# A change to a kernel

A Trainium2 kernel in raw Bass. Each change is traced through the code before it is run; then its result is given, and at the end why.

## The inputs

From the reference program:

~~~python
D_MODEL = 1024
BATCH = 1
SEQ = 512
DEPTH = 1
DEC_BATCH = 8
DEC_SEQ = 4
PAST_LEN = 4096
PAGE_SIZE = 128
N_BRANCH = 4
BRANCH_W = D_MODEL // N_BRANCH
GDN_H = 4
GDN_DK = 64
GDN_DV = BRANCH_W // GDN_H
HG_H = 4
HG_DK = 64
HG_DV = BRANCH_W // HG_H
SSD_H = 8
SSD_P = BRANCH_W // SSD_H
SSD_N = 64
SSD_G = 2
ML_H = 4
ML_DK = 64
ML_DV = BRANCH_W // ML_H
CONV_K = 4
CHUNK = 64
D_FF = -(-8 * D_MODEL // (3 * 256)) * 256
EPS = 1e-6
NEG = -1e30
GDN_CONV_W = 2 * GDN_H * GDN_DK + GDN_H * GDN_DV
SSD_CONV_W = SSD_H * SSD_P + 2 * SSD_G * SSD_N
IN_SPLITS = (GDN_CONV_W, GDN_H * GDN_DV, GDN_H, GDN_H,
             HG_H * HG_DK, HG_H * HG_DK, HG_H * HG_DV, HG_H * HG_DV,
             SSD_H * SSD_P, SSD_CONV_W, SSD_H,
             ML_H * ML_DK, ML_H * ML_DK, ML_H * ML_DV, ML_H * ML_DV, ML_H, ML_H,
             N_BRANCH * D_MODEL)
kernel_name = 'hybrid_gdn_hgrn2_ssd_mlstm_step'
~~~

The reference program's inputs, by name, type and shape:

~~~text
x_prompt: float32 [1, 512, 1024]
x_sample: float32 [8, 4, 1024]
c_prompt: float32 [1, 1024]
c_sample: float32 [8, 1024]
state_gdn: float32 [1, 8, 4, 64, 64]
state_gdn_conv: float32 [1, 8, 3, 768]
state_hgrn: float32 [1, 8, 4, 64, 64]
state_ssd: float32 [1, 8, 8, 64, 32]
state_ssd_conv: float32 [1, 8, 3, 512]
state_mlstm_c: float32 [1, 8, 4, 64, 64]
state_mlstm_n: float32 [1, 8, 4, 64]
state_mlstm_m: float32 [1, 8, 4]
ada_w: float32 [1, 1024, 6144]
ada_b: float32 [1, 6144]
norm1_w: float32 [1, 1024]
norm2_w: float32 [1, 1024]
w_in: float32 [1, 1024, 7960]
gdn_conv_w: float32 [1, 4, 768]
gdn_conv_b: float32 [1, 768]
gdn_a_log: float32 [1, 4]
gdn_dt_bias: float32 [1, 4]
gdn_norm_w: float32 [1, 64]
hg_lb_logits: float32 [1, 256]
hg_norm_w: float32 [1, 64]
ssd_conv_w: float32 [1, 4, 512]
ssd_conv_b: float32 [1, 512]
ssd_a_log: float32 [1, 8]
ssd_dt_bias: float32 [1, 8]
ssd_d: float32 [1, 8]
ssd_norm_w: float32 [1, 256]
ml_b_i: float32 [1, 4]
ml_b_f: float32 [1, 4]
ml_norm_w: float32 [1, 64]
w_branch: float32 [1, 4, 256, 1024]
w_out: float32 [1, 1024, 1024]
ffn_w_in: float32 [1, 1024, 5632]
ffn_w_out: float32 [1, 2816, 1024]
final_norm_w: float32 [1024]
~~~

## The kernel

This version passes the check below. Parts that the changes do not touch are left out, as marked.

~~~python
from contextlib import ExitStack
import numpy as np
import concourse.bass as bass
from concourse import mybir
F32 = mybir.dt.float32
F32R = mybir.dt.float32r
U32 = mybir.dt.uint32
ALU = mybir.AluOpType
ACT = mybir.ActivationFunctionType
AX = mybir.AxisListType
P = 128
D = 1024
KD = D // P
T = 512
B0, C0, SCR = 5120, 8704, 11264
NB, ND = 8, 4
NS = NB * ND
TA = T + NS
HN = TA // 2
NT = T // P
FF = 2816
KF = FF // P
DK = 64
EPS = 1e-6
BIG = 1e30
R = 4
# ... lines 27 to 34 stand in the diff
BR = [GV, GV + 1, HI, HI + 1, SX, SX + 1, MV, MV + 1]
CONV_G, CONV_S = [0, 1, 2, 3, 4, 5], [18, 19, 20, 21]
R_G, R_S, R_M, NR, R_I, R_B = 4, 32, 64, 96, 96, 100
T_G, T_S, T_M, NCOL = 0, 4, 12, 16
LEVELS = [1, 2, 4, 8, 16, 32]
Y_BANK = [6, 0, 2, 6, 0]
MERGED, MERGED_HI = [0, 1, 2, 3, 6, 7, 8, 9], [14, 15, 16, 17, 28, 29, 4, 5]
GBUF = [10, 11, 24, 25, 20, 21]
Z_TILES = [2 * g + c for g in Z_ORDER for c in range(2)]
LAG = 8
PIECE = KF // 2 * P
M_GATE = len(Z_TILES)
M_WOUT = M_GATE + 4 * KD
M_FFA = M_WOUT + KD
M_FFB = M_FFA + 2 * KF
K_ID, K_B64, K_ONE, K_NEGS, K_RST, K_OWN, K_SGN, K_SUM = 0, 128, 256, 384, 416, 960, 968, 969
K_M64, K_NEG64, K_ID64, K_N = 978, 1362, 1426, 1490
V_ADAB, V_N1, V_N2, V_NF, V_GCW, V_GCB, V_SCW, V_SCB, V_1 = 0, 48, 56, 64, 72, 96, 102, 118, 122
V_SN, V_GN, V_HN, V_MN, V_2 = 122, 124, 125, 126, 127
def host_constants():
    c = np.zeros((P, K_N), np.float32)
    i = np.arange(P)
    c[:, K_ID:K_ID + P] = np.eye(P)
    c[:, K_B64:K_B64 + P] = i[:, None] // DK == i[None] // DK
    c[:, K_ONE:K_ONE + P] = 1
    m, l = i[:, None], i[None]
    for n, s in enumerate(LEVELS):
        c[:, K_M64 + n * DK:K_M64 + (n + 1) * DK] = ((m % DK // (2 * s) == l // (2 * s)) & (m % (2 * s) < s) & (l % (2 * s) >= s))[:, :DK]
    c[:, K_NEG64:K_NEG64 + DK] = np.where(m % DK <= l[:, :DK], 0, -BIG)
    c[:, K_ID64:K_ID64 + DK] = m % DK == l[:, :DK]
    m, l = m[:NS], l[:, :NS]
    c[:NS, K_NEGS:K_NEGS + NS] = np.where((m <= l) & (m // ND == l // ND), 0, -BIG)
    reset = np.ones(TA)
    reset[0:T:DK] = 0
    reset[T::ND] = 0
    c[:, K_RST:K_RST + TA] = reset
    c[:NS, K_OWN:K_OWN + NB] = i[:NS, None] // ND == np.arange(NB)
# ... lines 72 to 152 left out
SEQUENCE += [("mix", _n) for _n in range(EARLY)]
for _n in range(8):
    SEQUENCE += [("ada", _n), ("turn", _n)]
SEQUENCE += [("mix", _n) for _n in range(EARLY, 2 * len(MIX_ORDER))]
# ... lines 157 to 169 left out
def units_through(f):
    return TILE_DONE[2 * MIX_ORDER.index(f // 2) + f % 2]
NEEDS = {
# ... lines 173 to 192 left out
SAMPLE_COSTS = {"g_tokens": 0.9, "g_scale": 1.3, "g_bcast": 0.4, "g_diff": 0.7, "g_decay": 0.34, "g_kk": 0.5, "g_lower": 1.0,
                "g_first": 0.4, "g_t1": 0.3, "g_x": 0.5, "g_xc": 0.3, "g_y": 0.5, "g_upd": 0.8, "g_qk": 0.5, "g_aq": 0.3,
                "g_sk": 0.5, "g_skc": 0.25, "g_u": 2.2, "g_uc": 0.5, "g_ut": 0.4, "g_utc": 3.3, "g_out": 2.2, "g_outc": 0.6,
                "g_state": 2.0, "g_statec": 3.4, "h_qk": 0.4, "h_diag": 0.6, "h_dec": 0.5, "h_sc": 0.42, "h_add": 1.0,
                "h_kd": 0.6, "h_tok": 0.5, "h_tokc": 0.6, "h_out": 2.2, "h_outc": 3.2, "h_state": 2.0, "h_statec": 3.4,
# ... lines 198 to 208 left out
def shared_order(chains):
# ... lines 210 to 215 left out
    split, stage_ = 1, 0
    for e in range(2):
        when[("lo", 0, e)] = 0.0
    left = {c: sum(cost(name, eng, t) + 0.1 for t, name, eng in stages) for c, stages in chains.items()}
    while unit < UNITS or any(at[c] < len(chains[c]) for c in chains):
        best = None
        for c in chains:
            if at[c] >= len(chains[c]):
                continue
            t, name, eng = chains[c][at[c]]
            needs = [when.get(("x", n[1]) if n[0] == "x" else n) for n in NEEDS.get((c, t, name), [])]
            if None in needs:
                continue
            start = max([free[eng], ready[c]] + needs)
            rank = start - WEIGHT * left[c]
            if best is None or rank < best_rank - 1e-9:
                best, best_rank = (start, c, t, name, eng), rank
        if evac:
            start = max(free["act"], evac[0][0])
            if best is None or start <= best[0]:
                best = (start, "x", evac[0][1], "read", "act")
        late, freed = when.get(("s", NT, "s_statec")), when.get(("x", ADA_READ[6]))
        late = max(late, freed + LOADED) if late is not None and freed is not None else None
        if split < (EARLY if late is None else len(mix_tiles)):
            e, side = stage_ // 2, stage_ % 2
            need = ("hi", split, e) if side else ("half", split - 1, e)
            if need in when:
                eng = "dve" if side else "act"
                start = max(free[eng], when[need], late if split >= EARLY else 0.0)
                if best is None or start <= best[0]:
                    best = (start, "x", split, ("lo" if side else "hi") + str(e), eng)
        if unit < UNITS:
            kind, v = SEQUENCE[unit]
            bank = part_ % 2 if kind == "mix" else 0 if kind == "ada" else 1
            needs = [("x", BANK_FREE[(unit, bank)])] if BANK_FREE[(unit, bank)] else []
            if kind == "turn":
# ... lines 252 to 257 stand in the diff
            start = max([free["pe"]] + [when.get(n, 0.0) for n in needs] + ([late + 4.0] if behind and late else []))
            if filler and known:
                for c in chains:
                    if at[c] < len(chains[c]):
                        t, name, eng = chains[c][at[c]]
                        begin = max(free[eng], ready[c]) + (0.0 if eng == "pe" else cost(name, eng, t) + 0.1)
                        if begin < start + FILL:
                            known = False
            if known and (best is None or start < best[0]):
                best = (start, "x", unit, f"part{part_}", "pe")
        start, c, t, name, eng = best
        if c == "x" and name == "read":
            free[eng] = start + 0.5
            when[("x", t + 1)] = free[eng]
            evac.pop(0)
        elif c == "x" and eng != "pe":
            free[eng] = start + 0.7
            when[(name[:2], split, stage_ // 2)] = free[eng] + 0.1
            stage_ += 1
            if stage_ == 4:
                split, stage_ = split + 1, 0
        elif c == "x":
            kind, v = SEQUENCE[t]
            free[eng] = start + {"mix": 1.55, "ada": 0.9, "turn": 0.9}[kind]
            if kind == "mix" and part_ % 2:
                when[("half", v, part_ // 2)] = free[eng] + 0.1
            if (unit, part_) in RESULT:
                evac.append((free[eng] + 0.1, RESULT[(unit, part_)]))
            part_ += 1
            if part_ == PARTS[kind]:
                unit, part_ = unit + 1, 0
        else:
            free[eng] = start + cost(name, eng, t)
            ready[c] = free[eng] + 0.1
            when[(c, t, name)] = ready[c]
            at[c] += 1
            left[c] -= cost(name, eng, t) + 0.1
        out.append((c, t, name, eng))
    while evac:
        out.append(("x", evac.pop(0)[1], "read", "act"))
    return out
def trunk(nc, A, O):
    ctx = ExitStack()
    with ctx:
# ... lines 302 to 306 left out
        ps = ctx.enter_context(nc.psum_tensor("ps", [P, 8, 512], F32))
# ... lines 308 to 332 left out
        twice = [("ring", [P, R, SLOT]),
# ... lines 334 to 336 left out
                 ("high", [P, KD, TA])]
        guards = [nc.sbuf_tensor(name, shape, F32) for name, shape in twice]
        ring, hT, pj, scr, _ = (g.__enter__() for g in guards)
# ... lines 340 to 349 left out
        Q_s, Q_g, Q_h, Q_c = (pj[:, f:f + 2, :].rearrange("k a n -> k (a n)")[:, 0:1024].rearrange("k (p b v) -> k p b v", p=2, b=NB)
                              for f in (SZ, GZ, HG, SB))
# ... lines 352 to 387 left out
        gates = [pj[:, f, :] for f in GBUF] + [Er[:, :], Vr[:, :]]
        def piece(m):
            if m < M_GATE:
                n, e = first["z"] + m // 2, m % 2
                return n, ring[:, n % R, :].rearrange("p (k c) -> p k c", k=KD)[:, :, e * P:(e + 1) * P]
            if m < M_WOUT:
                n, e = first["gate"] + (m - M_GATE) // 2, m % 2
# ... lines 395 to 416 left out
        d_q = {n: sem(f"d_q_{n}") for n in ("gdn", "hgrn", "ssd", "mlstm")}
# ... lines 418 to 420 left out
        w_split_hi, w_split = sem("w_split_hi"), sem("w_split")
        w_done = sem("w_done")
        gate_read = sem("gate_read")
# ... lines 424 to 426 left out
        z_ready = sem("z_ready")
        q_out = {n: sem(f"q_out_{n}") for n in ("ssd", "gdn", "hgrn", "mlstm")}
# ... lines 429 to 448 left out
        gdn = Chain(gdn_s, [s for t in (PRE, *PAIRS) for s in gdn_stages(t)])
        hgrn = Chain(hgrn_s, [s for t in (PRE, *PAIRS) for s in hgrn_stages(t)])
# ... lines 451 to 458 left out
        phases = [("ada1", 8), ("window", len(MIX_ORDER) + 16), ("z", len(Z_ORDER)), ("gate", 16), ("wout", 4), ("ffa", 22), ("ffb", 16)]
# ... lines 460 to 463 left out
        counts = dict(phases)
        window, last_unit, load_of = [("ada1", n) for n in range(8)], {}, {}
        for u, (kind, v) in enumerate(SEQUENCE):
            if kind == "mix" and v % 2 == 0:
                load_of[("mixer", v // 2)] = len(window)
                window.append(("mixer", v // 2))
            if kind == "mix":
                last_unit[("mixer", v // 2)] = RESULT[(u, 3)]
            if kind == "ada":
                for e in range(2):
                    load_of[("ada2", 2 * v + e)] = len(window)
                    window.append(("ada2", 2 * v + e))
# ... lines 476 to 484 left out
        def _(sp):
# ... lines 486 to 492 left out
            def load(kind, slot, idx):
                full = ring[:, slot, :]
                if kind in ("ada1", "ada2", "mixer", "z", "wout"):
                    src = kp({"ada1": "ada_w", "ada2": "ada_w", "mixer": "w_in", "z": "w_in", "wout": "w_out"}[kind])
                    if kind in ("mixer", "z"):
                        c0 = GROUP_COLS[(MIX_ORDER if kind == "mixer" else Z_ORDER)[idx]]
# ... lines 499 to 507 left out
                        sp.dma_start(dst[:, :, e, :], kp("w_in")[:, :, c0:c0 + P]).then_inc(w_in_slot[slot], 16)
                elif kind == "ffa":
                    dst = full.rearrange("p (k e c) -> p k e c", k=KD, e=2)
                    for e in range(2):
                        sp.dma_start(dst[:, :, e, :], kp("ffn_w_in")[:, :, bass.ds(idx * P + e * FF, P)]).then_inc(w_in_slot[slot], 16)
                else:
                    dst = full[:, 0:11 * P].rearrange("p (k c) -> p k c", c=P)
                    e, d = idx
                    for k0, k1 in ((0, 6), (6, 11)):
                        sp.dma_start(dst[:, k0:k1, :], kp("ffn_w_out")[:, 11 * e + k0:11 * e + k1, bass.ds(d * P, P)]).then_inc(w_in_slot[slot], 16)
            def vectors():
                rows = lambda a, n: A[a].rearrange("o (r c) -> (o r) c", c=P)
                for name, at, n in (("ada_b", V_ADAB, 48), ("norm1_w", V_N1, 8), ("norm2_w", V_N2, 8),
                                    ("gdn_conv_b", V_GCB, 6), ("ssd_conv_b", V_SCB, 4)):
                    sp.dma_start(vrow[at:at + n, 0, :], rows(name, n)).then_inc(d_vec, 16)
                sp.dma_start(vrow[V_NF:V_NF + 8, 0, :], A["final_norm_w"].rearrange("(r c) -> r c", c=P)).then_inc(d_vec, 16)
                sp.dma_start(vrow[V_GCW:V_GCW + 24, 0, :], A["gdn_conv_w"].rearrange("o k (r c) -> (o k r) c", c=P)).then_inc(d_vec, 16)
                sp.dma_start(vrow[V_SCW:V_SCW + 16, 0, :], A["ssd_conv_w"].rearrange("o k (r c) -> (o k r) c", c=P)).then_inc(d_vec, 16)
                sp.dma_start(vrow[0:2, 1, :], rows("ssd_norm_w", 2)).then_inc(d_vec, 16)
                for n, name in enumerate(("gdn_norm_w", "hg_norm_w", "ml_norm_w")):
                    for h in range(2):
                        sp.dma_start(vrow[2 + n:3 + n, 1, h * DK:(h + 1) * DK], A[name]).then_inc(d_vec, 16)
                sp.dma_start(hrow[0:1, 256:264], A["ssd_d"]).then_inc(d_vec, 16)
                sp.dma_start(hrow[0:1, 0:256], A["hg_lb_logits"]).then_inc(d_vec, 16)
            def slot_of(kind, idx):
                return (first[kind] + idx) % R
            for idx in range(counts["ada1"]):
                if idx == R:
                    vectors()
                if idx >= R:
                    sp.wait_ge(w_used, idx - R + 1)
                load("ada1", slot_of("ada1", idx), idx)
            sp.wait_ge(zeroed, 1)
            for at, c0, w in ((R_G, C_GA, 4), (R_S, C_DT, 8), (R_M, C_MF, 4), (R_B, C_GB, 4), (R_I, C_MI, 4)):
                sp.dma_start(wsm[:, :, at:at + w], kp("w_in")[:, :, c0:c0 + w]).then_inc(d_wsm, 16)
            for at, name, c in ((R_G, "gdn_dt_bias", 0), (R_S, "ssd_dt_bias", 0), (R_M, "ml_b_f", 0),
                                (R_G, "gdn_a_log", 1), (R_S, "ssd_a_log", 1), (R_M, "ml_b_i", 2)):
# ... lines 545 to 551 stand in the diff
                if held == "ada1":
                    sp.wait_ge(w_used, hidx + 1)
                else:
                    sp.wait_ge(x_done, last_unit[(held, hidx)] + 1)
                load(kind, n % R, idx)
                if n == 11:
                    pre.after(sp, 0, "xc7")
                    sp.dma_start(x_out, part(0, KD * TA)).then_inc(d_xout, 16)
                    sp.dma_start(s_hist[0:3 * NB, :], A["state_ssd_conv"][0].rearrange("b k c -> (b k) c")).then_inc(d_hist, 16)
                    pre.after(sp, 0, "norm1")
                    sp.wait_ge(d_xout, 16)
                    sp.dma_start(g_hist[0:3 * NB, :], A["state_gdn_conv"][0].rearrange("b k c -> (b k) c")).then_inc(d_hist, 16)
                if n == 14:
                    for p in range(2):
                        for q in range(2):
                            at, h = slice(q * DK, (q + 1) * DK), 2 * p + q
                            for Qx, name, d in ((Q_g, "state_gdn", "gdn"), (Q_h, "state_hgrn", "hgrn")):
                                sp.dma_start(Qx[at, p], A[name][0, :, h].rearrange("b k v -> k b v")).then_inc(d_q[d], 16)
                            sp.dma_start(Q_n[at, p, :], A["state_mlstm_n"][0, :, h].rearrange("b k -> k b")).then_inc(d_q["mlstm"], 16)
                    for g in range(2):
                        for j in range(4):
                            sp.dma_start(Qs(Q_s)[g * DK:(g + 1) * DK, j], A["state_ssd"][0, :, 4 * g + j].rearrange("b n v -> n b v")).then_inc(d_q["ssd"], 16)
            rest.after(sp, NT, "s_statec")
            for p in range(2):
                for q in range(2):
                    sp.dma_start(Q_c[q * DK:(q + 1) * DK, p], A["state_mlstm_c"][0, :, 2 * p + q].rearrange("b k v -> k b v")).then_inc(d_q["mlstm"], 16)
            stored_at = [0]
            def store(dst, src):
                sp.dma_start(dst, src).then_inc(stored, 16)
                stored_at[0] += 16
            def heads(dst, S):
                for p in range(2):
                    for q in range(2):
                        store(dst[2 * p + q], S[q * DK:(q + 1) * DK, p])
            def qheads(dst, S, name):
                for p in range(2):
                    for q in range(2):
                        sp.dma_start(dst[:, 2 * p + q].rearrange("b k v -> k b v"), S[q * DK:(q + 1) * DK, p]).then_inc(q_out[name], 16)
            def lift_weights(d):
                if d >= 2:
                    sp.wait_ge(lin_done, 4 * (d - 1))
                sp.dma_start(wb_slot[d % 2], A["w_branch"][0].rearrange("n (k p) c -> p (n k) c", p=P)[:, :, d * P:(d + 1) * P]).then_inc(d_wb[d % 2], 16)
            for g in range(2):
                for j in range(4):
                    sp.dma_start(O[13][0, :, 4 * g + j].rearrange("b n v -> n b v"), Qs(Q_s)[g * DK:(g + 1) * DK, j]).then_inc(q_out["ssd"], 16)
                    store(O[5][0, 0, 4 * g + j], S_s[g * DK:(g + 1) * DK, j])
            gdn.after(sp, NT, "g_statec")
            qheads(O[10][0], Q_g, "gdn")
# ... lines 600 to 609 stand in the diff
                    lift_weights(0)
                    rest.after(sp, NT, "m_normc")
                    lift_weights(1)
                    qheads(O[15][0], Q_c, "mlstm")
                if idx in (2, 3, 4):
                    out, S = ((4, S_h), (2, S_g), (7, S_c))[idx - 2]
                    if idx == 3:
                        gdn.after(sp, PAIRS[-1], "g_outc11")
                    heads(O[out][0, 0], S)
                if idx in (5, 6):
                    p = idx - 5
                    for q in range(2):
                        store(O[16][0, :, 2 * p + q].rearrange("b k -> k b"), Q_n[q * DK:(q + 1) * DK, p, :])
                        store(O[8][0, 0, 2 * p + q].unsqueeze(1), S_n[q * DK:(q + 1) * DK, p, 0:1])
                if idx == 7:
                    store(O[9][0].rearrange("o h -> h o"), MTr[R_M:R_M + 4, T - 1:T])
                    store(O[17][0].rearrange("b h -> h b"), MTr[R_M:R_M + 4, T + ND - 1:TA:ND])
                    sp.dma_start(part(0, KD * TA), x_out).then_inc(d_xin, 16)
                if idx >= 8 and idx % 2 == 0:
                    lift_weights(idx // 2 - 2)
            for idx in range(R):
                sp.wait_ge(w_split, M_GATE + 2 * (counts["gate"] - R + idx) + 2)
                load("wout", slot_of("wout", idx), idx)
                if idx % 2 == 0:
                    lift_weights(6 + idx // 2)
            for idx in range(R):
                sp.wait_ge(w_split, M_WOUT + 2 * idx + 2)
                load("ffa", slot_of("ffa", idx), idx)
            with sp.Fori(0, 4) as i:
                for r in range(R):
                    sp.wait_ge(w_split, i * (2 * R) + (M_FFA + 2 * r + 2))
                    load("ffa", slot_of("ffa", r), i * R + (R + r))
            for idx in range(5 * R, counts["ffa"]):
                sp.wait_ge(w_split, M_FFA + 2 * (idx - R) + 2)
                load("ffa", slot_of("ffa", idx), idx)
            for idx in range(R):
                sp.wait_ge(w_split, M_FFB - 2 * (R - idx) + 2)
                load("ffb", slot_of("ffb", idx), (idx % 2, idx // 2))
            with sp.Fori(0, 3) as i:
                for r in range(R):
                    sp.wait_ge(w_split, i * R + (M_FFB + r + 1))
# ... lines 651 to 657 left out
            for name, n in (("ssd", 8), ("gdn", 4), ("hgrn", 4), ("mlstm", 4)):
                sp.wait_ge(q_out[name], 16 * n)
# ... lines 660 to 679 left out
        def _(pe):
# ... lines 681 to 697 left out
            for d in range(KD):
# ... lines 699 to 705 left out
                for h in range(2):
                    last = mm(ps[:, 4 + h, 0:HN], ones, hT[:, d, h * HN:(h + 1) * HN], d == 0, d == KD - 1)
# ... lines 708 to 715 left out
            def sum_squares(d, n):
                pe.wait_ge(squared, n + d + 1)
                for h in range(2):
                    last = mm(ps[:, 4 + h, 0:HN], ones, pair_buf[d % 2][:, h * HN:(h + 1) * HN], d == 0, d == KD - 1)
# ... lines 720 to 724 left out
            def unit_part(u, part_):
# ... lines 726 to 729 left out
                if kind == "mix":
# ... lines 731 to 734 left out
                    for k in range(4 * e, 4 * e + 4):
                        if v == 0 and h == 0:
                            pe.wait_ge(h_split, k + 2)
                        c = slice(h * HN, (h + 1) * HN)
                        last = three(ps[:, bank, 0:HN], wh[:, k % 4, :], wl[:, k % 4, :], h_hi[:, k, c], h_lo[:, k, c], k == 0, k == KD - 1)
# ... lines 740 to 858 left out
            def gdn_pe():
# ... lines 860 to 864 left out
                for n in range(4):
                    gdn.begin(pe, PRE, f"g_l2_{n}")
                    for h in range(2):
                        last = mm(ps[:, 4 + h, 0:HN], b64, part(544 * n, TA)[:, h * HN:(h + 1) * HN])
# ... lines 869 to 1126 left out
            def rest_pe():
                rest.begin(pe, PRE, "s_w")
                pe.wait_ge(h_split, KD + 1)
                for h in range(2):
                    c = slice(h * HN, (h + 1) * HN)
                    for k in range(KD):
                        last = three(ps[:, 2 + h, 0:HN], wsm_hi[:, k, :], wsm_lo[:, k, :], h_hi[:, k, c], h_lo[:, k, c], k == 0, k == KD - 1)
# ... lines 1134 to 1148 left out
                for t in range(NT + 1):
# ... lines 1150 to 1161 left out
                    for r in blocks_of(t):
                        for g in range(2):
                            mm(ps[r, 2 + g, 0:l], pj[half(g), SB, tok(r)], pj[half(g), SC, tok(r)])
                    tr(ps[0:w, 2, 128:256], pj[:, SB, c])
# ... lines 1166 to 1202 left out
                    pe.wait_ge(d_q["ssd"], 128)
# ... lines 1204 to 1222 left out
                for t in range(NT + 1):
# ... lines 1224 to 1257 left out
                    else:
                        rest.begin(pe, t, "m_out")
                        pe.wait_ge(d_q["mlstm"], 128)
# ... lines 1261 to 1286 left out
            def product(m, bank, hi, lo, start=True, stop=True, at=None, tiles_split=None, tiles=act_split):
                pe.wait_ge(w_split, (m if at is None else at) + 1)
                wh, wl = parts(m)
                n = len(hi)
                for k in range(n):
                    if tiles_split is not None:
                        pe.wait_ge(tiles, tiles_split + k + 1)
                    for h in range(2):
                        c = slice(h * HN, (h + 1) * HN)
                        o = ps[:, bank + h, 0:HN]
# ... lines 1297 to 1299 left out
                last.then_inc(w_done, 1)
            h_parts = [h_hi[:, k, :] for k in range(KD)], [h_lo[:, k, :] for k in range(KD)]
            for k in range(M_WOUT + LAG):
                if k < M_WOUT:
                    if k >= 2:
                        pe.wait_ge(gate_read, k - 1)
                    product(k, 2 * (k % 2), *h_parts)
                if 2 <= k < 6:
                    n = k - 2
                    mid.begin(pe, 0, f"o_ss{n}")
                    for f in range(2):
                        for h in range(2):
                            last = mm(ps[:, 4 + 2 * f + h, 0:HN], ones if n == 2 else b64, rms[n][f][:, h * HN:(h + 1) * HN])
                    last.then_inc(mid_s, 1)
                if k >= M_GATE + LAG:
                    j = k - M_GATE - LAG
# ... lines 1316 to 1322 left out
                    for h in range(2):
                        for kk in range(2):
                            last = mm(ps[:, 4 + 2 * (j % 2) + h, 0:HN], wb_slot[d % 2][:, 2 * n + kk, :],
                                      pj[:, BR[2 * n + kk], h * HN:(h + 1) * HN], kk == 0, kk == 1)
# ... lines 1327 to 1347 left out
            pe.wait_ge(w_split, M_FFA + 2)
            for k in range(KD):
                pe.wait_ge(act_split, KD + 2 + k)
                for e in range(2):
                    wh, wl = parts(M_FFA + e)
                    for h in range(2):
                        c = slice(h * HN, (h + 1) * HN)
                        last = three(ps[:, 4 * e + h, 0:HN], wh[:, k, :], wl[:, k, :], h_hi[:, k, c], h_lo[:, k, c], k == 0, k == KD - 1)
                    if k == KD - 1:
                        last.then_inc(w_done, 1)
# ... lines 1358 to 1400 left out
        def _(act):
            pre.begin(act, 0, "silc")
            act.wait_ge(d_c, 32)
            act.activation(ctok(pj)[0:NB + 1, :], ctok(pj)[0:NB + 1, :], ACT.Silu).then_inc(pre_s, 1)
            def ada_out(b):
                act.activation(ada_rows[:, b * 512:(b + 1) * 512], ps[:, (2, 3, 6, 7)[b], :], ACT.Copy)
            for d in range(KD):
# ... lines 1408 to 1410 left out
                pre.begin(act, 0, f"xc{d}")
                act.activation(xT0[:, d, 0:T], ps[:, 0, :], ACT.Copy)
                act.activation(xT0[:, d, T:TA], ps[:, 1, 0:NS], ACT.Copy)
                act.drain().then_inc(pre_s, 1)
            act.wait_ge(w_used, KD)
            ada_out(3)
            def rsqrt(chain, name, dst, src, scale):
                chain.begin(act, 0, name)
                act.wait_ge(zeroed, 2)
                act.activation(dst, src, ACT.Ln, scale=scale, bias=colp[:, 3:4])
                act.drain()
                act.activation(dst, dst, ACT.Exp, scale=-0.5)
                act.drain().then_inc(chain.sem, 1)
            two = lambda b: b.rearrange("p (h n) -> p h n", h=2)
            rsqrt(pre, "rs1", two(rstd[:, :]), ps[:, 4:6, 0:HN], 1.0 / D)
            def weights_high(i, e):
                raw, _ = mix_weights(i, e)
                n = load_of[("mixer", i // 2)]
                landed(act, n % R, n)
                if i and e == 0:
                    act.wait_ge(x_half, i)
                elif i:
                    act.wait_ge(x_done, TILE_DONE[i - 1])
                act.activation(mix_hi(e), raw, ACT.Copy).then_inc(x_split_hi, 1)
            for e in range(2):
                weights_high(0, e)
            pre.begin(act, 0, "norm1")
            act.wait_ge(normed, 1)
            act.activation(h_hi[:, :, T:TA], hT[:, :, T:TA], ACT.Copy).then_inc(h_split_hi, 1)
            for k in range(KD):
                act.wait_ge(normed, k + 2)
                act.activation(h_hi[:, k, 0:T], hT[:, k, 0:T], ACT.Identity, bias=mod[:, k, 0:1]).then_inc(h_split_hi, 1)
            act.drain().then_inc(pre_s, 1)
            def read_group(g):
                act.wait_ge(x_done, g + 1)
                u, part_ = READ_OF[g]
# ... lines 1447 to 1454 stand in the diff
                else:
                    c0 = 16 + 4 * v
                    act.activation(mod[:, c0:c0 + 4, :].rearrange("p c b -> p (c b)"), ps[:, 1, 0:36], ACT.Copy).then_inc(x_read, 1)
            def gdn_act():
                for n, f in enumerate(CONV_G):
                    gdn.begin(act, PRE, f"g_silu{n}")
                    act.activation(pj[:, f, :], g_acc[:, 544 * (n % 2):544 * (n % 2 + 1)], ACT.Silu).then_inc(gdn_s, 1)
                    yield
                for n in range(4):
                    gdn.begin(act, PRE, f"g_l2r{n}")
                    x = part(2176 + 544 * n, TA)
                    act.activation(two(x), ps[:, 4:6, 0:HN], ACT.Ln, bias=colp[:, 3:4])
                    act.drain()
                    act.activation(x, x, ACT.Exp, scale=-0.5).then_inc(gdn_s, 1)
                    yield
                for t in PAIRS:
                    w, n4 = (P, 512) if t < NT else (NS, 4 * NS)
                    gdn.begin(act, t, "g_decay")
                    act.activation(gD[0:w, 0:n4], gD[0:w, 0:n4], ACT.Exp).then_inc(gdn_s, 1)
                    yield
                    gdn.begin(act, t, "g_t1")
                    act.activation(gT[0:w, 0:n4], ps[0:w, 4, 0:n4], ACT.Copy).then_inc(gdn_s, 1)
                    yield
                    for n in levels_of(t)[1:]:
                        gdn.begin(act, t, f"g_xc{n}")
                        act.activation(gX[0:w, 0:n4], ps[0:w, 4, 0:n4], ACT.Copy).then_inc(gdn_s, 1)
                        yield
                    gdn.begin(act, t, "g_skc")
                    if t < NT:
                        act.activation(g_w[:, 0:256], ps[:, 4, P:P + 256], ACT.Copy)
                        act.activation(g_sk.rearrange("k (j b x) -> k b j x", j=2, b=2),
                                       ps[:, 4:6, :].rearrange("k b (a x) -> k b a x", x=P)[:, :, 0:4:3, :], ACT.Copy)
                        act.drain().then_inc(gdn_s, 1)
                    else:
                        act.activation(g_sk[:, 0:2 * w], ps[:, 4, 0:2 * w], ACT.Copy).then_inc(gdn_s, 1)
                    yield
            def hgrn_act():
# ... lines 1492 to 1502 left out
                for m in range(2):
                    act.activation(pj[:, HQ + m, :], pj[:, HQ + m, :], ACT.Silu)
# ... lines 1505 to 1527 left out
            def rest_act():
                rest.begin(act, PRE, "s_whi")
                act.wait_ge(d_wsm, 80)
                act.activation(wsm_hi, wsm, ACT.Copy).then_inc(rest_s, 1)
# ... lines 1532 to 1535 left out
                act.activation(two(Vr[0:32, :]), ps[R_I:P, 2:4, 0:HN], ACT.Sigmoid)
# ... lines 1537 to 1540 left out
                act.drain()
                act.activation(ln, e, ACT.Ln, bias=1.0)
                act.drain().then_inc(rest_s, 1)
                yield
                rest.begin(act, PRE, "s_rexp")
                act.activation(Er[0:NR, :], Er[0:NR, :], ACT.Exp)
                act.activation(RK(scr), RK(scr), ACT.Exp)
                act.activation(Vr[R_M:NR, :], MTr[R_M:NR, :], ACT.Exp, scale=-1.0)
                act.drain().then_inc(rest_s, 1)
                yield
                for n, f in enumerate(CONV_S):
                    rest.begin(act, PRE, f"s_silu{n}")
                    act.activation(pj[:, f, :], s_acc[:, 544 * (n % 2):544 * (n % 2 + 1)], ACT.Silu).then_inc(rest_s, 1)
                    yield
                for name, n in (("s_decay", 8), ("m_decay", 4)):
                    for t in range(NT + 1):
                        w, l = (P, DK) if t < NT else (NS, NS)
                        rest.begin(act, t, name)
                        act.activation(bD[0:w, 0:n * l], bD[0:w, 0:n * l], ACT.Exp).then_inc(rest_s, 1)
                        yield
            gens = {"g": gdn_act(), "h": hgrn_act(), "s": rest_act()}
            for chain, t, name, engine in order:
                if engine == "act" and chain == "x" and name == "read":
                    read_group(t)
                elif engine == "act" and chain == "x":
                    weights_high(t, int(name[-1]))
                elif engine == "act":
                    next(gens[chain])
            def high(m, at=None, n_at=None):
                n, src = piece(m)
                landed(act, n % R, n if n_at is None else n_at)
                if m >= 2:
                    act.wait_ge(w_done, (m if at is None else at) + (-1))
                hi, _ = parts(m)
                act.activation(hi, src, ACT.Copy).then_inc(w_split_hi, 1)
            rest.after(act, NT, "m_normc")
# ... lines 1577 to 1586 stand in the diff
                    act.wait_ge(lin_read, k - len(gates) + 1)
                act.activation(two(gates[k % len(gates)]), ps[:, 2 * (k % 2):2 * (k % 2) + 2, 0:HN], ACT.Sigmoid).then_inc(gate_read, 1)
# ... lines 1589 to 1606 stand in the diff
                        act.activation(two(rms[n][f]), ps[:, 4 + 2 * f:6 + 2 * f, 0:HN], ACT.Ln,
                                       scale=1.0 / (P if n == 2 else DK), bias=colp[:, 3:4])
                    act.drain().then_inc(mid_s, 1)
                    for f in range(2):
# ... lines 1611 to 1626 stand in the diff
            for d in range((4 * KD - 4 - LAG) // 4, 6):
                merged_high(d)
            act.wait_ge(lin_done, 4 * KD - 3)
            merged_high(6)
            merged_high(7)
            for j in range(KD):
                high(M_WOUT + j + 2)
            rsqrt(mid, "rs2", two(rstd[:, :]), ps[:, 4:6, 0:HN], 1.0 / D)
            act.wait_ge(normed, KD + 2)
            act.activation(h_hi[:, :, T:TA], hT[:, :, T:TA], ACT.Copy).then_inc(high_done, 1)
            for k in range(KD):
                act.wait_ge(normed, KD + k + 3)
                act.activation(h_hi[:, k, 0:T], hT[:, k, 0:T], ACT.Identity, bias=mod[:, 24 + k, 0:1]).then_inc(high_done, 1)
            def ff_act(i, r, last=False):
                e = r % 2
                m = M_FFA + 2 * ((r + 1) % R) if not last else M_FFB
                for q in range(2):
                    at = i * 2 + (M_FFA + 2 + q)
                    high(m + q, at=at, n_at=i + (first["ffa"] + 1) if not last else None)
                    if q == 0:
                        act.wait_ge(w_done, i * 2 + (M_FFA + 1))
                        act.wait_ge(lin_read, i + (4 * KD - 1))
                        act.activation(two(pair_buf[e][:, :]), ps[:, 2 * e:2 * e + 2, 0:HN], ACT.Silu).then_inc(tile_read, 1)
            with act.Fori(0, KF // R) as i:
                for r in range(R):
                    ff_act(i * R + r, r)
            ff_act(KF - 2, 0)
            for k in range(8):
                act.activation(f_hi[k], pj[:, 8 + k, :], ACT.Copy).then_inc(act_hi, 1)
            ff_act(KF - 1, 1, last=True)
            mid.after(act, 0, "ffac")
            for k in range(8, KF):
                act.activation(f_hi[k], pj[:, 8 + k, :], ACT.Copy).then_inc(act_hi, 1)
            with act.Fori(0, 3) as i:
                for r in range(R):
                    high(M_FFB + (2 + r) % R, at=i * R + (M_FFB + 2 + r), n_at=i * R + (first["ffb"] + 2 + r))
            for q in range(2):
                high(M_FFB + 14 + q)
            rsqrt(mid, "rs3", two(rstd[:, :]), ps[:, 4:6, 0:HN], 1.0 / D)
# ... lines 1666 to 1671 left out
        def _(dve):
# ... lines 1673 to 1764 left out
            two = lambda b: b.rearrange("p (h n) -> p h n", h=2)
# ... lines 1766 to 1788 left out
            def rest_pre():
# ... lines 1790 to 1796 left out
                ts(two(z), ps[0:NR, 2:4, 0:HN], colp[0:NR, 0:1], cst[0:NR, K_SGN:K_SGN + 1], ADD, MUL)
# ... lines 1798 to 1817 left out
                cp(two(iv[R_M:NR, :]), ps[R_I:P, 2:4, 0:HN])
# ... lines 1819 to 1947 left out
            def gdn_samples_dve():
# ... lines 1949 to 2005 left out
                gdn.begin(dve, t, "g_statec")
# ... lines 2007 to 2089 left out
            def hgrn_dve():
                yield from hgrn_pre()
                for t in PAIRS:
# ... lines 2093 to 2169 left out
                    hgrn.begin(dve, t, "h_statec")
# ... lines 2171 to 2308 left out
                        yield
            gens = {"g": gdn_dve(), "h": hgrn_dve(), "s": rest_dve()}
            for chain, t, name, engine in order:
                if engine == "dve" and chain == "x":
                    weights_low(t, int(name[-1]))
                elif engine == "dve":
                    next(gens[chain])
            mid.begin(dve, 0, "mod2")
            gdn.after(dve, PAIRS[-1], "g_outc11")
            hgrn.after(dve, PAIRS[-1], "h_outc1")
            rest.after(dve, NT, "m_normc")
            dve.wait_ge(x_read, GROUPS)
            tt(mod[:, 16:48, :], mod[:, 16:48, :], ada_bias(16, 48), ADD)
            done(mid)
            def low(m, at=None):
                _, src = piece(m)
                hi, lo = parts(m)
                dve.wait_ge(w_split_hi, (m if at is None else at) + 1)
                dve.tensor_tensor(lo, src, hi.bitcast(F32), SUB).then_inc(w_split, 1)
            for m in range(3):
                low(m)
            for n in range(4):
                gate_t = (GZ, HG, SZ, MO)[n]
                mid.begin(dve, 0, f"o_sq{n}")
                if n == 2:
                    dve.wait_ge(z_ready, 2)
                for f in range(2):
                    o = pj[:, BR[2 * n + f], :]
                    if n == 2:
                        tt(o, o, pj[:, gate_t + f, :], MUL)
                    dve.tensor_tensor(rms[n][f], o, o, MUL)
                done(mid)
                low(n + 3)
            for n in range(4):
                gate_t = (GZ, HG, SZ, MO)[n]
                dve.wait_ge(rms_ready, n + 1)
                for f in range(2):
# ... lines 2346 to 2362 stand in the diff
            for k in range(4 * KD):
                if M_GATE + k + LAG + 1 < M_WOUT + 2:
                    low(M_GATE + k + LAG + 1)
                dve.wait_ge(lin_done, k + 1)
                dve.wait_ge(gate_read, M_GATE + k + 1)
                lift = ps[:, 4 + 2 * (k % 2):6 + 2 * (k % 2), 0:HN]
                gate_t = two(gates[k % len(gates)])
                out = merged_t(pj, k // 4)
                if k % 4 == 0:
                    dve.tensor_tensor(two(out), gate_t, lift, MUL).then_inc(lin_read, 1)
                    dve.drain()
                else:
                    dve.tensor_tensor(two(Rr[:, :]), gate_t, lift, MUL).then_inc(lin_read, 1)
                    dve.drain()
                    dve.tensor_tensor(out, out, Rr[:, :], ADD)
                    dve.drain()
                    if k % 4 == 3:
                        dve.drain().then_inc(merged, 1)
                if k % 4 == 0 and k >= 8:
                    merged_low(k // 4 - 2)
            mid.begin(dve, 0, "upc")
            done(mid)
            merged_low(6)
            merged_low(7)
            dve.wait_ge(d_xin, 16)
            def residual(pieces, d, c0):
                par = d % 2
                dve.wait_ge(w_done, pieces)
                gt = mod[:, c0 + d, :]
                n1 = T - HN
                dve.scalar_tensor_tensor(out=xT[:, d, 0:HN], in0=ps[:, 2 * par, 0:HN], scalar=gt[:, 0:1], in1=xT[:, d, 0:HN], op0=MUL, op1=ADD)
                dve.scalar_tensor_tensor(out=xT[:, d, HN:T], in0=ps[:, 2 * par + 1, 0:n1], scalar=gt[:, 0:1], in1=xT[:, d, HN:T], op0=MUL, op1=ADD)
                m = Rr[:, 0:NS].rearrange("p (b t) -> p b t", t=ND)
                tt(m, ps[:, 2 * par + 1, n1:HN].rearrange("p (b t) -> p b t", t=ND), gt[:, 1:9].unsqueeze(2).to_broadcast([P, NB, ND]), MUL)
                dve.tensor_tensor(xT[:, d, T:TA], xT[:, d, T:TA], Rr[:, 0:NS], ADD)
                dve.drain().then_inc(tile_read, 1)
# ... lines 2399 to 2402 left out
            for d in range(KD):
                low(M_WOUT + d + 2)
# ... lines 2405 to 2419 left out
            def ff_dve(i, r, last=False):
                e = r % 2
                m = M_FFA + 2 * ((r + 1) % R) if not last else M_FFB
                low(m, at=i * 2 + (M_FFA + 2))
                low(m + 1, at=i * 2 + (M_FFA + 3))
                dve.wait_ge(tile_read, i + (tiles_before["ffa"] + 1))
                dve.wait_ge(w_done, i * 2 + (M_FFA + 2))
                out = pj[:, 8 + i, :] if isinstance(i, int) else pj[:, bass.ds(i + 8, 1), :].rearrange("p o n -> p (o n)")
                dve.tensor_tensor(two(out), two(pair_buf[e][:, :]), ps[:, 4 + 2 * e:6 + 2 * e, 0:HN], MUL).then_inc(lin_read, 1)
# ... lines 2429 to 2442 left out
            for d in range(KD):
                if d < KD - 1:
                    low(M_FFB + 2 * d + 2)
                    low(M_FFB + 2 * d + 3)
# ... lines 2447 to 2501 left out
~~~

## The check

Each version is built for the chip and then run in the instruction-level simulator with its race detector on. The run must end, and the outputs must be finite and agree with the reference within bounds. A version can fail by a data race, a semaphore race, a deadlock, NaN or inf, wrong values, a read of memory that it has not written, or a refusal by the build. The simulator fills memory that was never written with NaN and refuses most reads of bytes that still belong to an earlier tile.

## Change 1, to the kernel above

~~~diff
--- before.py
+++ after.py
@@ -27,8 +27,8 @@
 SLOT = 2048
 MIX_ORDER = [0, 1, 2, 9, 10, 4, 5, 6, 11, 12, 13]
 EARLY = 2 * len(MIX_ORDER)
-MIX_ORDER += [8, 14]
-Z_ORDER = [3, 7]
+MIX_ORDER += [8, 14, 3, 7]
+Z_ORDER = []
 GROUP_COLS = [0, 256, 512, 768, 1032, 1288, 1544, 1800, 2056, 2312, 2568, 2832, 3088, 3344, 3600]
 C_GB, C_GA, C_DT, C_MI, C_MF, C_GATE = 1024, 1028, 2824, 3856, 3860, 3864
 GQ, GK, GV, GZ, HQ, HF, HI, HG, SZ, SX, SB, SC, MQ, MK, MV, MO = 0, 2, 4, 6, 8, 10, 12, 14, 16, 18, 20, 21, 22, 24, 26, 28
@@ -252,6 +252,8 @@
                 needs.append(("x", ADA_READ[v]))
             if kind == "mix":
                 needs.append(("lo", v, part_ // 2))
+                if v >= EARLY and MIX_ORDER[v // 2] in (3, 7):
+                    needs.append(("g", NT, "g_statec") if MIX_ORDER[v // 2] == 3 else ("h", NT, "h_statec"))
             behind = kind == "mix" and v >= EARLY
             filler = unit >= EARLY
             known = all(n in when for n in needs) and not (behind and late is None)
@@ -545,7 +547,7 @@
                 w = A[name].shape[1]
                 sp.dma_start(colp[at:at + w, c:c + 1], A[name].rearrange("o h -> h o")).then_inc(d_row, 16)
             sp.dma_start(hrow[64:68, 0:NB * 5:5], A["state_mlstm_m"][0].rearrange("b h -> h b")).then_inc(d_st, 16)
-            loads = window + [("z", n) for n in range(counts["z"])]
+            loads = window
             for n in range(8, len(loads)):
                 kind, idx = loads[n]
                 held, hidx = loads[n - R]
@@ -600,10 +602,10 @@
             hgrn.after(sp, NT, "h_statec")
             qheads(O[12][0], Q_h, "hgrn")
             for idx in range(counts["gate"]):
-                if idx < 2:
+                if idx < R:
                     sp.wait_ge(x_done, TILE_DONE[EARLY + 2 * idx + 1])
                 else:
-                    sp.wait_ge(w_split, 2 * idx - 2)
+                    sp.wait_ge(w_split, 2 * (idx - R) + 2)
                 load("gate", slot_of("gate", idx), idx)
                 if idx == 1:
                     hgrn.after(sp, PAIRS[-1], "h_outc1")
@@ -1447,8 +1449,8 @@
                 kind, v = SEQUENCE[u]
                 if kind == "mix":
                     f, h = 2 * MIX_ORDER[v // 2] + v % 2, part_ % 2
-                    if f == SZ:
-                        act.wait_ge(q_out["ssd"], 128)
+                    if f in (SZ, GZ, HG):
+                        act.wait_ge(*{SZ: (q_out["ssd"], 128), GZ: (q_out["gdn"], 64), HG: (q_out["hgrn"], 64)}[f])
                     act.activation(pj[:, f, h * HN:(h + 1) * HN], ps[:, h, 0:HN], ACT.Copy).then_inc(x_read, 1)
                 elif kind == "ada":
                     act.activation(rstd[:, 0:512], ps[:, 0, :], ACT.Copy).then_inc(x_read, 1)
@@ -1577,10 +1579,6 @@
             high(0)
             hgrn.after(act, PAIRS[-1], "h_outc1")
             high(1)
-            def z_out(m):
-                act.wait_ge(w_done, m + 1)
-                act.wait_ge(q_out[("gdn", "hgrn")[m // 2]], 64)
-                act.activation(two(pj[:, Z_TILES[m], :]), ps[:, 2 * (m % 2):2 * (m % 2) + 2, 0:HN], ACT.Copy).then_inc(gate_read, 1)
             def gate_out(k):
                 act.wait_ge(w_done, M_GATE + k + 1)
                 if k >= len(gates):
@@ -1589,18 +1587,17 @@
             def merged_high(d):
                 act.wait_ge(merged, d + 1)
                 act.activation(m_hi[d], merged_t(pj, d), ACT.Copy).then_inc(act_hi, 1)
-            for z in (SZ, SZ + 1):
+            act.drain()
+            for z in (SZ, SZ + 1, GZ, GZ + 1, HG, HG + 1):
                 act.activation(pj[:, z, :], pj[:, z, :], ACT.Silu).then_inc(z_ready, 1)
-            act.drain()
             for z in (MO, MO + 1):
                 act.activation(pj[:, z, :], pj[:, z, :], ACT.Sigmoid).then_inc(z_ready, 1)
-            for m in range(M_GATE + 2):
+            for m in range(6):
                 n = m - 2
                 high(m + 2)
-                if m < M_GATE:
-                    z_out(m)
-                else:
-                    gate_out(m - M_GATE)
+                if m == GBUF.index(SB):
+                    act.wait_ge(q_out["mlstm"], 64)
+                gate_out(m)
                 if n >= 0:
                     mid.begin(act, 0, f"o_rs{n}")
                     for f in range(2):
@@ -1611,16 +1608,10 @@
                         act.activation(rms[n][f], rms[n][f], ACT.Exp, scale=-0.5)
                     act.drain().then_inc(rms_ready, 1)
             act.drain()
-            high(M_GATE + 4)
-            gate_out(2)
-            for z in (GZ, GZ + 1, HG, HG + 1):
-                act.activation(pj[:, z, :], pj[:, z, :], ACT.Silu).then_inc(z_ready, 1)
-            for k in range(3, 4 * KD):
-                if k == GBUF.index(SB):
-                    act.wait_ge(q_out["mlstm"], 64)
+            for k in range(6, 4 * KD):
+                high(k + 2)
                 if k == len(GBUF):
                     act.wait_ge(branch_ready, 1)
-                high(M_GATE + k + 2)
                 gate_out(k)
                 if k >= LAG + 4 and (k - LAG) % 4 == 0 and k < 4 * KD - 3:
                     merged_high((k - LAG) // 4 - 1)
@@ -2346,17 +2337,16 @@
                     o = pj[:, BR[2 * n + f], :]
                     wn = (V_GN, V_HN, V_SN + f, V_MN)[n]
                     stt(o, o, vt[:, wn:wn + 1], rms[n][f], MUL, MUL)
-                low(n + 7)
+                if n + 7 <= LAG + 1:
+                    low(n + 7)
             for n in range(4):
                 gate_t = (GZ, HG, SZ, MO)[n]
                 if n != 2:
-                    dve.wait_ge(z_ready, (6, 8, 2, 4)[n])
+                    dve.wait_ge(z_ready, (4, 6, 2, 8)[n])
                     for f in range(2):
                         o = pj[:, BR[2 * n + f], :]
                         tt(o, o, pj[:, gate_t + f, :], MUL)
                 dve.drain().then_inc(branch_ready, 1)
-            low(11)
-            low(12)
             def merged_low(d):
                 dve.wait_ge(act_hi, d + 1)
                 dve.tensor_tensor(m_lo[d], merged_t(pj, d), m_hi[d].bitcast(F32), SUB).then_inc(act_split, 1)
~~~

### Trace

1. The diff in order:
- Order lists: groups 3 and 7 (GZ, HG) become mixer groups 13 and 14, and `Z_ORDER` is empty.
- Scheduler: the parts of those tiles need `g_statec` or `h_statec`.
- SP: `loads = window`. The gate loads use `idx < R` with `x_done`, then `w_split` at `2 * (idx - R) + 2`.
- `read_group`: waits on `q_out` for SZ, GZ and HG.
- ACT tail: `z_out` is gone, the Silu passes are grouped, `gate_out(0..5)` sits in the short loop and k = 6..31 in the long one.
- DVE: `low(n + 7)` becomes conditional, the `z_ready` targets change, and `low(11)` and `low(12)` are removed.

2. Constants. `Z_TILES` is empty, so `M_GATE` = 0, `M_WOUT` = 32, `M_FFA` = 40 and `M_FFB` = 84. `EARLY` is 22. The window holds 8 ada1 loads plus 15 + 16, so 39 in all. Before it was 8 + 13 + 16, plus 2 z loads, also 39. `first["gate"]` therefore stays 39.

3. Gate loads, first trips. The last window loads are 35..38, mixer groups 11..14. Gate idx 0..3 takes loads 39..42, whose slots were held by 35..38. The wait `TILE_DONE[EARLY + 2 * idx + 1]` names tiles 23, 25, 27 and 29, the second tile of each holder. Idx 4 (load 43, slot 3) replaces gate 0 (load 39, slot 3) and waits for `w_split` 2, that is, pieces 0 and 1. Idx 8 (load 47, slot 3) replaces gate 4, pieces 8 and 9, and waits for `w_split` 10. These formulas hold if every piece adds one to `w_split` exactly once.

4. Can the new `q_out` waits in `read_group` deadlock? SP issues the gdn store after `gdn.after(sp, NT, "g_statec")`. The scheduler lists a GZ part only once `("g", NT, "g_statec")` is in `when`, and the read follows its part. HG likewise follows `h_statec`. SP's earlier wait for `s_statec` is covered by `late`. The last window loads wait only on ada2 units, which precede tile 22. No cycle appears in the printed lines.

5. GZ and HG bytes. Q_g and Q_h live in those tiles until the stores have read them. A full count of 64 is four DMAs at 16 each, and ACT waits for it before its first write to the tile pair. The Trainium skill's DMA page says that only the full increment means all data has landed, and 64 is the full total here. The second tile of each pair is written later on ACT. This closes.

6. `z_ready`. ACT increments in the order SZ (2), GZ (4), HG (6), MO (8). DVE's targets for n = 0 (GZ), 1 (HG), 3 (MO) are 4, 6 and 8, and n = 2 had its wait for 2 at `o_sq2`. The targets agree.

7. ACT pieces. `high(0)` and `high(1)`, then `high(m + 2)` for m = 0..5 gives 2..7, and `high(k + 2)` for k = 6..31 gives 8..33. The wout loop `high(M_WOUT + j + 2)` starts at 34. Each piece appears once. `gate_out` covers 0..5 and 6..31. The mlstm wait comes at `GBUF.index(SB)` = 4, before tile 20 is written, and `branch_ready` is awaited at k = 6, before Er.

8. DVE pieces, run by hand. `for m in range(3)` gives 0, 1, 2. The `o_sq` loop's `low(n + 3)` gives 3..6. The next loop has `if n + 7 <= LAG + 1` with LAG = 8, so the bound is 9: n = 0, 1, 2 give 7, 8, 9, and n = 3 (10) is skipped. Then `for k in range(4 * KD)` runs `low(M_GATE + k + LAG + 1)`: at k = 0 that is 0 + 0 + 8 + 1 = 9. Is piece 9 really split twice? In the old code the sequence was 7..10, 11, 12, and then 4 + 0 + 9 = 13, with no repeat. Now 9 is followed by 9, then 10, 11, up to 33 at k = 24. The repeat is real.

9. Counts after the repeat. The first `low(9)` brings `w_split` to 10 and the second to 11, with piece 10 not yet split. Every later wait is satisfied one piece early: `product(10)` waits for 11, which the second `low(9)` supplies.

10. What the second `low(9)` touches. It reads the ring slot of gate 4 (slot 3), reads the hi part of piece 9 and writes its lo part. Its only wait is `w_split_hi` ≥ 10, already met. Against it:
- SP at idx 8: `w_split` ≥ 10 holds from the first `low(9)`, so the DMA into slot 3 may start. No line orders that write with DVE's second read of slot 3.
- PE: `product(9)` waits for `w_split` 10, also met by the first `low(9)`, and reads the lo part as moving data or weights. The second `low(9)` writes those bytes and waits for nothing from PE. In between PE has `product(8)` and, because k ≥ 8, lift 0. DVE's `lin_done` wait stands after the repeated `low`.
The intervening SP work does not close the first pair, because nothing makes DVE finish the second read before the DMA.

11. Could the same bytes be rewritten harmlessly? The lo values would be equal if slot 3 were intact, but the accesses are still unordered. Once slot 3 holds gate 8, the values are wrong too. Then `product(10)` can read the lo buffer while `low(10)` writes it, a third unordered pair. Later pieces carry the same offset of one.

12. Remaining place: the x restore at SP idx 7 now waits for `w_split` 8 instead of 12. It writes `part(0, KD * TA)`. The definition of `rms` is left out, so no finding is drawn.

13. Semaphores. `w_split` is incremented only on DVE, in order, so the extra count is not a semaphore race. Surplus counts block nobody, so a hang is unlikely. The first fault is the duplicated `low(9)`, unordered with the ring DMA and with PE's `product(9)`, present whatever the schedule. Wrong values would come only behind it. The forecast is a data race report.

Verdict before the run: it fails with a data race (chance of passing: 3 in 100).

### Result

The version deadlocked.

~~~text
DeadlockException: Deadlock detected!
simulate(): machine quiescent with 7 timeline(s) still parked — deadlock:
  Core 0: DVE waits for ACT, ACT waits for DVE.
  The program has branches, so an instruction said to be still to come may never run.
  Core 0: DVE is stuck at I-11234 (TensorTensor, kernel.py:2318): w_split_hi (Sem118) is 9 and must be >= 10. ACT I-9449 (Activation, kernel.py:1577) would add 1, but comes 4 instructions after I-9445, where ACT is stuck; 50 more instructions would add to it.
  Core 0: ACT is stuck at I-9445 (EventSemaphore, just before kernel.py:1586): branch_ready (Sem137) is 0 and must be >= 1. DVE I-11245 (Drain, just before kernel.py:1666) would add 1, but comes 9 instructions after I-11234, where DVE is stuck; 3 more instructions would add to it.
  Core 0: PL is stuck at I-11965 (EventSemaphore, just after kernel.py:680): barrier_Pool_Activation_PE_DVE_SP_gather (Sem96) is 0 and must be >= 4. SP I-11962 (Drain) would add 1, but comes 112 instructions after I-314, where SP is stuck; 3 more instructions would add to it.
  Core 0: PE is stuck at I-5340 (EventSemaphore, just before kernel.py:684): gate_read (Sem121) is 6 and must be >= 7. ACT I-9446 (Activation, kernel.py:1586) would add 1, but comes 2 instructions after I-9445, where ACT is stuck; 25 more instructions would add to it.
  Core 0: SP is stuck at I-314 (DMACopy, kernel.py:510): w_split (Sem119) is 9 and must be >= 10. DVE I-11234 (TensorTensor, kernel.py:2318) would add 1, but DVE is stuck at it; 59 more instructions would add to it.
~~~

## Trying a fix

DVE waits for `w_split_hi` 10 in `low(9)`, at n = 2 of the normalising loop. ACT's short loop ends with `high(7)`; at k = 6 it runs `high(8)`, bringing the count to 9, then waits for `branch_ready` 1. `high(9)` belongs to k = 7, while DVE's first `branch_ready` increment follows that loop. The bound `LAG + 1` set off this cycle and the duplicate split of step 8. With M_GATE = 0 the loop must stop at piece 8, since the k loop starts at 9; moving ACT's wait would expose Er. SP, PE and PL only wait behind. The same renumbering cut the x restore's cover: `w_split` 12 came after all branch products, 8 comes after n = 0 only. The definition of `rms` is left out, so as a precaution the restore waits for `branch_ready` 4.

~~~diff
--- before.py
+++ after.py
@@ -627,4 +627,5 @@
                     store(O[9][0].rearrange("o h -> h o"), MTr[R_M:R_M + 4, T - 1:T])
                     store(O[17][0].rearrange("b h -> h b"), MTr[R_M:R_M + 4, T + ND - 1:TA:ND])
+                    sp.wait_ge(branch_ready, 4)
                     sp.dma_start(part(0, KD * TA), x_out).then_inc(d_xin, 16)
                 if idx >= 8 and idx % 2 == 0:
@@ -2338,5 +2339,5 @@
                     wn = (V_GN, V_HN, V_SN + f, V_MN)[n]
                     stt(o, o, vt[:, wn:wn + 1], rms[n][f], MUL, MUL)
-                if n + 7 <= LAG + 1:
+                if n + 7 <= LAG:
                     low(n + 7)
             for n in range(4):
~~~

DVE now splits 7 and 8 before `branch_ready`, both reachable from ACT's printed order, then 9 to 33 once each, so every `w_split` target means its own piece again. SP's new wait needs pieces 0 to 8, gate loads 0 to 4 and, through ACT's `q_out["mlstm"]` wait, the mlstm stores of idx 1, all issued before idx 7, so it adds no cycle. The remaining risk is an overlap in left-out lines between mixer scratch and the gate stage, hidden so far by the deadlock. Chance of passing: 82 in 100.

The patched version passed the check.

The pass confirms that stopping at `low(8)` cures the cycle and the repeat; it was not run on a chip. SP's `branch_ready` wait guesses where `rms` lies: it is order that the deadlock did not call for. It holds back only the x restore: the next load, gate 8, waits for `w_split` 10, which DVE now reaches only after its fourth `branch_ready` increment. That moving ACT's wait "would expose Er" also rests on left-out lines.

## Why change 1 failed

The rule comes from the code: no `low` that DVE runs before its first `branch_ready` increment may need a `high` that stands behind ACT's wait for it.

Before the change ACT had issued up to `high(11)` ahead of that wait, in `for k in range(3, 4 * KD)`, while DVE split no piece above 10 before its drains.

A chip would hang too (not run): these are plain semaphore waits, and the Trainium skill's page on debugging hangs names unsatisfiable waits as a usual cause.

The trace in hindsight. Step 10 went wrong: "Its only wait is `w_split_hi` ≥ 10, already met." It took the first `low(9)` as done and never asked whether `high(9)` could be issued before it. Step 7 had both facts, `high(k + 2)` from k = 6 and the `branch_ready` wait at k = 6, but recorded only that each piece appears once.

Step 13's "a hang is unlikely", reasoned from surplus counts, is therefore false, as is its claim that the race is the first fault. The duplicate of step 8 is real in the code, but execution never reaches the second `low(9)`. The races of steps 10 and 11 were not reached in the run, and the patched version has neither, since it splits piece 9 once.

Step 12 rightly drew no finding: whether the earlier x restore touches bytes still in use rests on left-out lines, and the pass does not settle it, since the patched version adds a wait there.

To carry over. When a change alters how far one engine runs ahead in a hi/lo weight pipeline, count the producer's pieces issued before each of its waits and compare with the pieces the other engine consumes before it signals that wait. Checking that every piece appears once does not show this.
